# A change to a kernel

A Trainium2 kernel in raw Bass. Each change is traced through the code before it is run; then its result is given, and at the end why.

## The inputs

From the reference program:

~~~python
D_MODEL = 2048
BATCH = 1
SEQ = 256
DEPTH = 1
GRID_W = 64
CTX_LEN = 256
EPS = 1e-6
MLA_HEADS = 8
MLA_NOPE = 128
MLA_ROPE = 64
MLA_V = 128
MLA_Q_RANK = 512
MLA_KV_RANK = 512
MLA_SCALE = (MLA_NOPE + MLA_ROPE) ** -0.5
ROPE_BASE = 10000.0
NA_HEADS = 4
NA_HEAD_DIM = 128
NA_KH = 8
NA_KW = 16
NA_SCALE = NA_HEAD_DIM ** -0.5
FN_GROUPS = 4
FN_CH = 128
MLA_WIDTH = MLA_HEADS * MLA_V
NA_WIDTH = NA_HEADS * NA_HEAD_DIM
FN_WIDTH = FN_GROUPS * FN_CH
MIX_WIDTH = MLA_WIDTH + NA_WIDTH + FN_WIDTH
IN_SPLITS = (MLA_Q_RANK, MLA_KV_RANK, MLA_ROPE, NA_WIDTH, NA_WIDTH, NA_WIDTH, FN_WIDTH)
IN_COLS = sum(IN_SPLITS)
D_FF = 5632
CONV_W = 3
Q_BLOCK = 128
HEAD_DIM = 64
A_Q_HEADS = 16
A_KV_HEADS = 4
A_GROUP = A_Q_HEADS // A_KV_HEADS
WINDOW = 128
B_HEADS = 16
BLOCK = 128
D_FF_2 = ((8 * D_MODEL // 3 + 255) // 256) * 256
A_Q_W = A_Q_HEADS * HEAD_DIM
A_KV_W = A_KV_HEADS * HEAD_DIM
B_W = B_HEADS * HEAD_DIM
IN_WIDTH = sum(IN_SPLITS_2)
_drawn_inputs = setup_inputs
def setup_inputs(seed=0):
    out = dict(first_inputs(seed))
    for name, value in second_inputs(seed + 1).items():
        if name != "x":
            out[name + "_2"] = value
    return out
def setup_inputs(seed=0):
    import zlib
    import numpy as np
    out = dict(_drawn_inputs(seed))
    spreads = {}
    factors = {'g_attn': 7.577,
     'g_ffn': 3.292,
     'g_q': 8.0,
     'g_kv': 8.0,
     'na_rpb': 8.0,
     'conv_b': 4.058,
     'norm_mix_g_2': 5.144,
     'sink_logits_2': 17.777,
     'norm_ffn_g_2': 4.065,
     'norm_final_g_2': 7.653}
    for name, (base, spread) in spreads.items():
        noise = np.random.default_rng([zlib.crc32(name.encode()), seed]).standard_normal(out[name].shape)
        drawn = base * np.exp(spread * noise) if base else spread * noise
        out[name] = __import__('jax').numpy.asarray(drawn.astype(out[name].dtype))
    for name, factor in factors.items():
        out[name] = (out[name] * factor).astype(out[name].dtype)
    return out
~~~

## The kernel

This version passes the check below. Parts that the changes do not touch are left out, as marked.

~~~python
from contextlib import ExitStack
import numpy as np
import concourse.bass as bass
from concourse import mybir
F32 = mybir.dt.float32
F32R = mybir.dt.float32r
ALU = mybir.AluOpType
ACT = mybir.ActivationFunctionType
AX_X = mybir.AxisListType.X
P = 128
D = 2048
T = 256
KT = D // P
FF = 5632
FT = FF // P
R = 4
RR = 6
LEAD = R
LAG = 2
# ... lines 20 to 25 stand in the diff
RT = RANK // P
MLA_SCALE = (NOPE + ROPE) ** -0.5
NA_H, NA_ROWS, GRID_W, NA_KH, NA_KW = 4, 4, 64, 8, 16
# ... lines 29 to 41 left out
                  ("sink", 2 * A_H), ("eps", 1)):
    _vec(_name, _n)
NV = VEC["_n"]
# ... lines 45 to 56 stand in the diff
               ("bra", 16), ("brb", 16), ("out2", 4 * CPG), ("up2", 22 * CPG), ("down2", 2 * FT)):
    _stage(_s, _n)
# ... lines 59 to 66 stand in the diff
    for _i in range(sum(q[0] == _s for q in CHUNKS)):
        EXTRA[AT[(_s, _i)]] = _per
for _c in (AT[("uqn", 1)], AT[("uqn", 3)], AT[("uqr", 1)]):
    EXTRA[_c] = 1
_i = 0
while sum(EXTRA.values()) < 96:
    EXTRA[AT[("out", 2 * _i)]] = 1
    _i += 1
for _j in range(8):
    for _i in (2, 5, 8, 11):
        EXTRA[AT[("up", 2 * CPG * _j + _i)]] = 1
# ... lines 78 to 84 stand in the diff
POS = {q: i for i, q in enumerate(SEQ)}
FIRST_EXTRA = {}
_n = 0
for _c in range(N_CHUNKS):
    FIRST_EXTRA[_c] = _n
    _n += EXTRA.get(_c, 0)
# ... lines 91 to 109 left out
for _i, (_s, _n) in enumerate((("ffn", KT), ("fin", KT), ("mix2", KT), ("ffn2", KT), ("fin2", KT))):
    NORM[_s] = (_t, 0, _i, _n)
    _t += 0 if _s == "fin" else _n
def host_tables():
    f = np.float32
    n = ROPE // 4
    freqs = (f(10000.0) ** (-np.arange(n, dtype=f) / f(n))).astype(f)
# ... lines 117 to 119 left out
    for half, where in enumerate((pos // GRID_W, pos % GRID_W)):
# ... lines 121 to 125 left out
    rope = np.zeros((P, 2 * T + P), f)
    for s in range(2):
        rope[s * ROPE:(s + 1) * ROPE, 0:T] = np.cos(ang)
# ... lines 129 to 135 stand in the diff
    cl = np.concatenate([np.cos(angl), np.sin(angl)], axis=1)
    c = np.arange(P)
    angc = 2 * np.pi * ((c[:, None] * c[None, :]) % P) / P
# ... lines 139 to 151 left out
    return dict(base_tab=base, rope_tab=rope, dft_tab=dft, na_mask=na_mask, stick_tab=stick, dist_tab=dist)
def two_blocks(nc, stream, cvec_d, c_bc_d, vecs_d, xc_d, x_d, rpb, w_fnet, base_tab, rope_tab, dft_tab, na_mask,
               stick_tab, dist_tab, outT):
    ctx = ExitStack()
    with ctx:
        def sem(name):
            return ctx.enter_context(nc.semaphore(name))
        top = [-(-nc.sbuf_base // 32) * 32]
        def place(name, shape, dt=F32, at=None):
            size = 4 * int(np.prod(shape[1:]))
            if at is None:
                at = top[0]
                top[0] += -(-size // 32) * 32
            assert at + size <= nc.sbuf_usable_end, (name, at + size - nc.sbuf_usable_end)
            return nc.alloc_sbuf_tensor_at(name, shape, dt, offset=at), at
        K1 = 1024
        raw, _ = place("raw", [P, RR, CH])
        hi, _ = place("hi", [P, R, CH], F32R)
        lo, _ = place("lo", [P, R, CH], F32R)
# ... lines 171 to 181 stand in the diff
        late_part, _ = place("late_part", [P, 4 * KT, 2])
        late, _ = place("late", [P, 4 * KT])
        ffn_gain, _ = place("ffn_gain", [P, KT])
        mask, _ = place("mask", [P, GRID_W])
        std, std_at = place("std", [P, T])
        rinv, _ = place("rinv", [P, 2, T])
        small, _ = place("small", [P, 8 * 24])
# ... lines 189 to 194 left out
        both, _ = place("both", [P, KT, 2, 2, T], F32R, both_at)
        holes, _ = place("holes", [P, 2 * KT, 2, T], F32, both_at)
        xc, _ = place("xc", [P, KT, 2, T], at=reg + 32 * K1)
        kn, _ = place("kn", [P, NA_H, 2, T], at=reg + 32 * K1)
        vn, _ = place("vn", [P, 4, GW], at=reg + 40 * K1)
        cqn, _ = place("cqn", [P, RT, 2, T], F32R, reg + 48 * K1)
        qn, _ = place("qn", [P, NA_H, T], at=reg + 48 * K1)
        f_sb, _ = place("f_sb", [P, 2, GW], at=reg + 52 * K1)
        bias, _ = place("bias", [P, NA_H, 2, T], at=reg + 56 * K1)
        ckvn, _ = place("ckvn", [P, RT, 2, 2 * T], F32R, reg + 64 * K1)
        prob, _ = place("prob", [P, 2, 2, 2 * T], at=reg + 64 * K1)
        probT, _ = place("probT", [P, 2, 4, T], at=reg + 72 * K1)
        c_bc, _ = place("c_bc", [P, D], at=reg + 80 * K1)
        qnope, _ = place("qnope", [P, MLA_H, T], at=home)
        qrope, _ = place("qrope", [P, MLA_H // 2, T], at=home + 8 * K1)
        kre, _ = place("kre", [P, 2, T], at=home + 12 * K1)
        kro, _ = place("kro", [P, 2, T], at=home + 14 * K1)
        dft, _ = place("dft", [P, 4 * T], at=tmp_at)
        dft_c, _ = place("dft_c", [P, 2 * P], at=std_at)
        wfn, _ = place("wfn", [P, FN_G, P], at=rope_at)
        uv, _ = place("uv", [P, FN_G, 2 * T], at=reg + 88 * K1)
        spec, _ = place("spec", [P, FN_G, T], at=reg + 52 * K1)
        of_raw, _ = place("of_raw", [P, FN_G, T], at=reg + 88 * K1)
        hid, _ = place("hid", [P, FT, 2, T], F32R, reg)
        sq_acc, _ = place("sq_acc", [P, 2, 2, T], at=reg + 88 * K1)
        sq_slot, _ = place("sq_slot", [P, 2, 2, T], at=reg + 92 * K1)
        gate, _ = place("gate", [P, 4, T], at=reg + 88 * K1)
        val, _ = place("val", [P, 4, T], at=reg + 92 * K1)
        qa, _ = place("qa", [P, PAIRS, T], at=reg)
        ka, _ = place("ka", [P, 2, T], at=reg + 8 * K1)
        va, _ = place("va", [P, 2, A_KV * HD], at=reg + 10 * K1)
        qkb, _ = place("qkb", [P, 2 * PAIRS, T], at=reg + 12 * K1)
        vb, _ = place("vb", [P, 2, B_H * HD], at=reg + 28 * K1)
        gates, _ = place("gates", [P, 2 * KT, T], at=reg + 36 * K1)
        W3 = 3 * P
        sa, _ = place("sa", [P, 2, 2, W3], at=reg + 68 * K1)
        saT, _ = place("saT", [P, 2, 2, W3], at=reg + 74 * K1)
        sp_, _ = place("sp_", [P, 2, 2, W3], at=reg + 80 * K1)
        zb, _ = place("zb", [P, 3, 2, W3], at=reg + 86 * K1)
        lnb, _ = place("lnb", [P, 2, W3], at=tmp_at)
        dist, _ = place("dist", [P, 2 * P], at=reg + 95 * K1)
        stick, _ = place("stick", [P, 4 * P], at=rope_at)
        pair2, _ = place("pair2", [P, KT, 2, T], F32R, reg)
        ps = ctx.enter_context(nc.psum_tensor("ps", [P, 8, 512], F32))
# ... lines 239 to 249 left out
        landed = [sem(f"landed{i}") for i in range(RR)]
        s_c, s_cbc, s_vecs, s_base, s_rope = sem("c_landed"), sem("cbc_landed"), sem("vecs_landed"), sem("base_landed"), sem("rope_landed")
        s_xc = [sem(f"xc_landed{i}") for i in range(4)]
# ... lines 253 to 259 stand in the diff
        late_sum, late_mod, late_gain = sem("late_sum"), sem("late_mod"), sem("late_gain")
        zeroed = sem("zeroed")
        c_sq, c_added, cq_hi, cq_lo, ckv_hi, ckv_lo = (sem("c_sq"), sem("c_added"), sem("cq_hi"), sem("cq_lo"),
# ... lines 263 to 296 left out
        def raw_of(p):
            return raw[:, p % RR, :]
        def split_view(part, c, k, n):
            return part[:, c % R, 0:k * n].rearrange("p (k n) -> p k n", k=k)
        def split_hi(e, a, b):
            for c in range(a, min(b, N_CHUNKS)):
                p = POS[("weights", c)]
                e.wait_ge(landed[p % RR], 16 * (p // RR + 1))
                if c >= R:
                    e.wait_ge(weights_used, c - R + 1)
                if CHUNKS[c][0] == "kr":
                    src = raw_of(p)[:, 0:CH // 2].rearrange("p (k n) -> p k n", n=ROPE)
                    dst = hi[:, c % R, :].rearrange("p (k j n) -> p k j n", j=2, n=ROPE)
                    e.activation(dst[:, :, 0], src, ACT.Copy)
                    e.activation(dst[:, :, 1], src, ACT.Copy).then_inc(hi_ready, 1)
                else:
                    e.activation(hi[:, c % R, :], raw_of(p), ACT.Copy).then_inc(hi_ready, 1)
        def split_lo(e, a, b):
            for c in range(a, min(b, N_CHUNKS)):
                p = POS[("weights", c)]
                e.wait_ge(hi_ready, c + 1)
                if CHUNKS[c][0] == "kr":
                    src = raw_of(p)[:, 0:CH // 2].rearrange("p (k n) -> p k n", n=ROPE)
                    dst = lo[:, c % R, :].rearrange("p (k j n) -> p k j n", j=2, n=ROPE)
                    top_ = hi[:, c % R, :].rearrange("p (k j n) -> p k j n", j=2, n=ROPE)
                    e.tensor_tensor(dst[:, :, 0], src, top_[:, :, 0].bitcast(F32), ALU.subtract)
                    e.tensor_tensor(dst[:, :, 1], src, top_[:, :, 1].bitcast(F32), ALU.subtract).then_inc(lo_ready, 1)
                else:
                    e.tensor_tensor(lo[:, c % R, :], raw_of(p), hi[:, c % R, :].bitcast(F32), ALU.subtract)\
                        .then_inc(lo_ready, 1)
                for i in range(FIRST_EXTRA[c], FIRST_EXTRA[c] + EXTRA.get(c, 0)):
                    late_dot(e, i)
        def late_dot(e, i):
            p = POS[("extra", i)]
            e.wait_ge(landed[p % RR], 16 * (p // RR + 1))
            if i == 0:
                e.wait_ge(c_ready, 1)
# ... lines 334 to 336 left out
        def late_bias(e, which):
# ... lines 338 to 340 left out
            e.tensor_tensor(late[:, a:b], late_part[:, a:b, 0], late_part[:, a:b, 1], ALU.add).then_inc(late_sum, 1)
            e.wait_ge(late_sum, n)
            e.tensor_tensor(late[:, a:b], late[:, a:b], vec("b_late", a, b - a), ALU.add).then_inc(late_mod, 1)
            e.wait_ge(late_mod, n)
        def group(e, c0, n_chunks, kpc, w, jobs, need=None):
            for ch in range(n_chunks):
                c = c0 + ch
                e.wait_ge(lo_ready, c + 1)
                for k in range(kpc):
# ... lines 350 to 352 left out
                    last = jobs(kt, split_view(hi, c, kpc, w)[:, k], split_view(lo, c, kpc, w)[:, k],
                                kt == 0, kt == n_chunks * kpc - 1)
                last.then_inc(weights_used, 1)
# ... lines 356 to 374 left out
        def _(e):
            e.dma_start(cvec[:], cvec_d).then_inc(s_c, 16)
            e.dma_start(base[:], base_tab).then_inc(s_base, 16)
# ... lines 378 to 384 stand in the diff
                if SEQ[p][0] == "weights" and CHUNKS[SEQ[p][1]][0] == "kr":
                    e.dma_start(raw_of(p)[:, 0:CH // 2], stream[p, :, 0:CH // 2]).then_inc(landed[p % RR], 16)
                else:
                    e.dma_start(raw_of(p), stream[p]).then_inc(landed[p % RR], 16)
            for i in range(4):
                e.dma_start(xc[:, 4 * i:4 * i + 4], xc_d[:, 4 * i:4 * i + 4]).then_inc(s_xc[i], 16)
# ... lines 391 to 397 left out
            for p in range(48, len(SEQ)):
# ... lines 399 to 407 left out
        def square(e, n, src, scale=None):
            if n >= 2:
                e.wait_ge(sq_added, n - 1)
            if scale is None:
                e.activation(sq_slot[:, n % 2], src, ACT.Square).then_inc(sq_piece, 1)
            else:
                e.activation(sq_slot[:, n % 2, 0], src[:, 0], ACT.Square, scale=scale[:, 0:1])
                e.activation(sq_slot[:, n % 2, 1], src[:, 1], ACT.Square, scale=scale[:, 1:2]).then_inc(sq_piece, 1)
        def add_square(e, n, acc, first, apart=1):
            e.wait_ge(sq_piece, n + 1)
            if first:
                e.tensor_copy(acc, sq_slot[:, n % 2]).then_inc(sq_added, 1)
            else:
                e.wait_ge(sq_added, n + 1 - apart)
                e.tensor_tensor(acc, acc, sq_slot[:, n % 2], ALU.add).then_inc(sq_added, 1)
# ... lines 423 to 439 left out
        def norm_scale(e, name, t, src, g, slot=0, out=None):
# ... lines 441 to 454 left out
        def norm_hi_part(e, name, shift=None):
            for t in range(KT):
                if t:
                    next_split(e, name, t - 1, split_hi)
                e.wait_ge(scaled, NORM[name][0] + t + 1)
                b = 0.0 if shift is None else shift(t)
                e.activation(pair[:, t, 0, :], tmp[:, t % 4, :], ACT.Copy if shift is None else ACT.Identity, bias=b)\
                    .then_inc(norm_hi, 1)
            next_split(e, name, KT - 1, split_hi)
        def norm_lo_part(e, name, t, shift=None):
            e.wait_ge(norm_hi, PAIRED[name] + t + 1)
            h = pair[:, t, 0, :].bitcast(F32)
            if shift is None:
                e.tensor_tensor(pair[:, t, 1, :], tmp[:, t % 4, :], h, ALU.subtract).then_inc(norm_lo, 1)
            else:
                e.scalar_tensor_tensor(out=pair[:, t, 1, :], in0=tmp[:, t % 4, :], scalar=shift(t), in1=h,
                                       op0=ALU.add, op1=ALU.subtract).then_inc(norm_lo, 1)
        def norm_apply(e, name, g, shift=None):
            for t in range(KT + 2):
# ... lines 474 to 477 left out
                if t >= 2:
                    norm_lo_part(e, name, t - 2, shift)
                    next_split(e, name, t - 2, split_lo)
        GT1, SH2, SC2, GT2 = (KT * i for i in range(4))
        def shift2(t):
            return late[:, SH2 + t:SH2 + t + 1]
# ... lines 484 to 492 stand in the diff
                    e.wait_ge(xc_lo, kt - 1)
                e.tensor_tensor(tmp[:, 2 * (kt % 2):2 * (kt % 2) + 2, :], xc[:, kt], rinv[:], ALU.mult)\
                    .then_inc(xc_scaled, 1)
            e.wait_ge(c_sq, 2)
            e.tensor_tensor(sq_acc[:, 0], sq_slot[:, 0], sq_slot[:, 1], ALU.add).then_inc(c_added, 1)
            for m in range(1, RT):
                e.wait_ge(c_sq, 2 + m + 1)
                e.wait_ge(c_added, m)
                e.tensor_tensor(sq_acc[:, 1], sq_acc[:, 1], sq_slot[:, (m - 1) % 2], ALU.add).then_inc(c_added, 1)
# ... lines 502 to 515 stand in the diff
                e.wait_ge(gain_ready, kt + 1)
                for v in range(2):
                    e.activation(t[:, v, :], t[:, v, :], ACT.Identity, bias=first_mod[:, kt, 2 + v:3 + v],
                                 scale=first_gain[:, kt, v:v + 1]).then_inc(xc_mod, 1)
                e.wait_ge(xc_mod, 2 * kt + 2)
# ... lines 521 to 548 stand in the diff
            e.wait_ge(weights_used, AT[("a", KT - 1)] + 1)
            for b in range(2):
                e.activation(sq_slot[:, b], by_two(ps[:, b, :]), ACT.Square).then_inc(c_sq, 1)
                for i in range(2):
                    e.activation(cqn[:, 2 * b + i, 0, :], half(b, i), ACT.Copy, scale=vec("g_q", 2 * b + i))\
                        .then_inc(cq_hi, 1)
            for m in range(RT):
# ... lines 556 to 559 left out
                dst = sq_acc[:, 1] if m == 0 else sq_slot[:, (m - 1) % 2]
                e.activation(dst, by_two(ps[:, 2 + m, :]), ACT.Square).then_inc(c_sq, 1)
                e.activation(ckvn[:, m, 0, :], ps[:, 2 + m, :], ACT.Copy, scale=vec("g_kv", m)).then_inc(ckv_hi, 1)
            def upto(a, stage, n):
                b = BASE[stage] + n + LEAD
                split_hi(e, a, b)
                return b
            e.wait_ge(weights_used, AT[("kr", 1)] + 1)
            e.wait_ge(zeroed, 2)
            e.wait_ge(xc_lo, KT)
            e.activation(tmp[:, 0, :], half(6, 0), ACT.Copy).then_inc(kr_copied, 1)
            e.activation(kre[0:64, 1, :], ps[0:64, 6, T:2 * T], ACT.Copy).then_inc(kr_copied, 1)
            e.activation(kro[64:P, 1, :], ps[64:P, 6, T:2 * T], ACT.Copy).then_inc(kr_copied, 1)
            at = upto(at, "kn", CPG - 1)
            e.wait_ge(weights_used, BASE["kn"] + CPG)
            for m in range(4):
                e.activation(kn[:, m], by_two(ps[:, (7, 0, 1, 2)[m], :]), ACT.Copy).then_inc(kn_copied, 1)
# ... lines 577 to 586 left out
            e.wait_ge(weights_used, BASE["vn"] + CPG)
            for tt in range(4):
                e.activation(vn[:, tt, :], ps[:, 3 + tt, :], ACT.Copy).then_inc(vn_copied, 1)
            for r in range(NA_ROWS):
                a0 = NA_KH - 1 - r
                src = rpb[:, :, a0:a0 + NA_ROWS, :].rearrange("w h a c -> w h (a c)")
                e.dma_start(bias[(r % 2) * GRID_W:(r % 2 + 1) * GRID_W, :, r // 2, :], src).then_inc(s_bias, 16)
            e.dma_start(mask[:], na_mask).then_inc(s_bias, 16)
            at = upto(at, "ukv", 2)
            for gg in range(2):
                e.wait_ge(weights_used, BASE["ukv"] + 2 * (gg + 1))
# ... lines 598 to 610 left out
            for n in range(N + 2):
                h, t = n // 2, n % 2
                if n == 2 * CPG:
                    e.wait_ge(weights_used, BASE["qn"] + CPG)
                    e.activation(qn[:, 0:2, :], by_two(ps[:, 1, :]), ACT.Copy).then_inc(qn_copied, 1)
                    e.activation(qn[:, 2:4, :], by_two(ps[:, 2, :]), ACT.Copy).then_inc(qn_copied, 1)
                if n < N:
# ... lines 618 to 620 left out
                    src = ps[:, 3 + n % 3, :] if h < MLA_H else prob[:, h % 2, t, :]
# ... lines 622 to 624 left out
                if n in OM_STEP:
                    for c in OM_STEP[n]:
# ... lines 627 to 629 left out
                        e.activation(pair[:, 2 * c:2 * c + 2, 0, :], qnope[:, 2 * c:2 * c + 2, :], ACT.Copy).then_inc(om_hi, 1)
                if n in (18, 19):
                    c = 2 * (n - 18)
                    e.wait_ge(fn_copied, 2)
                    e.activation(pair[:, HEADS + c:HEADS + c + 2, 0, :], of_raw[:, c:c + 2, :], ACT.Copy).then_inc(of_hi, 1)
                if n < CPG:
                    at = upto(at, "f", n + 1)
                elif n < 2 * CPG:
                    if n == CPG:
                        e.wait_ge(weights_used, BASE["f"] + CPG)
                        for tt in range(2):
                            e.activation(f_sb[:, tt, :], ps[:, 1 + tt, :], ACT.Copy).then_inc(f_copied, 1)
# ... lines 642 to 644 left out
                if n in (9, 10, 11, 12):
                    e.wait_ge(uv_done, n - 8)
                    e.activation(uv[:, n - 9, :], ps[:, 7, :], ACT.Copy).then_inc(uv_copied, 1)
# ... lines 648 to 669 left out
            def onto_x(at, stage, size, squares_of):
# ... lines 671 to 673 left out
                for g in range(4):
                    to = min(b + (g + 1) * size + LEAD + CPG, end - 1)
# ... lines 676 to 736 left out
            for g in range(2):
                for m in range(4):
                    e.wait_ge(sums_ready, SUMS["qa"] + 4 * g + m + 1)
                    e.activation(qa[:, 4 * g + m, :], tmp[:, m, :], ACT.Copy, scale=HD ** -0.5).then_inc(tmp_read, 1)
# ... lines 741 to 745 left out
            e.wait_ge(weights_used, BASE["kva"] + CPG)
            for tt in range(2):
                e.activation(va[:, tt, :], ps[:, 2 + tt, 0:A_KV * HD], ACT.Copy).then_inc(rows_copied, 1)
# ... lines 749 to 751 left out
            e.activation(qkb[:, 0:PAIRS, :], qkb[:, 0:PAIRS, :], ACT.Copy, scale=HD ** -0.5).then_inc(qb_scaled, 1)
            for g in range(2):
                b = BASE["vb"] + g * CPG + LEAD
                split_hi(e, b, b + CPG)
                e.wait_ge(weights_used, BASE["vb"] + (g + 1) * CPG)
                for tt in range(2):
                    e.activation(vb[:, tt, g * GW:(g + 1) * GW], ps[:, 4 + 2 * g + tt, :], ACT.Copy).then_inc(rows_copied, 1)
            e.preload_act_table_set("natural_log_exp_and_others")
            for i in range(PAIRS + 2):
# ... lines 761 to 787 left out
                if 1 <= i <= PAIRS:
# ... lines 789 to 792 left out
                    e.activation(saT[:, n % 2], ps[:, 4:6, 0:W3], ACT.Copy).then_inc(sw_flipc, 1)
# ... lines 794 to 806 left out
                if i < PAIRS:
                    e.wait_ge(weights_used, BASE["gates"] + (i + 1) * CPG)
                    for q in range(2):
                        e.activation(gates[:, 4 * i + 2 * q:4 * i + 2 * q + 2, :].rearrange("p a t -> p (a t)"),
                                     ps[:, 2 * (i % 2) + q, :], ACT.Copy).then_inc(gates_raw, 1)
                for t in O2_AT.get(i, ()):
                    e.wait_ge(o2_raw, 2 * (t % 4) + 2)
                    e.activation(pair[:, 2 * t:2 * t + 2, 0, :], qkb[:, 2 * t:2 * t + 2, :], ACT.Copy).then_inc(o2_hi, 1)
# ... lines 815 to 818 left out
            for g in range(4):
                b = BASE["bra"] + g * 4 + LEAD
                open_gates(g)
                split_hi(e, b, b + 4)
            for g in range(4):
                b = BASE["brb"] + g * 4 + LEAD
                open_gates(4 + g)
                split_hi(e, b, b + 4)
                for m in range(4):
                    t = 4 * g + m
                    e.wait_ge(merged, t + 1)
                    e.activation(pair2[:, t, 0, :], gates[:, t, :], ACT.Copy).then_inc(m_hi, 1)
# ... lines 831 to 833 left out
            ffn("up2", "down2", 1, False)
            onto_x(BASE["down2"] + LEAD + CPG, "down2", FT // 2, resid_squares("down2", SQ["fin2"]))
# ... lines 836 to 844 stand in the diff
                e.wait_ge(mod_ready, kt + 1)
                e.scalar_tensor_tensor(out=first_gain[:, kt], in0=first_mod[:, kt, 0:2], scalar=1.0,
                                       in1=vec("g_attn", kt).to_broadcast([P, 2]), op0=ALU.add, op1=ALU.mult)\
                    .then_inc(gain_ready, 1)
            def first_lo(kt):
# ... lines 850 to 876 stand in the diff
            for m in range(RT):
                e.wait_ge(cq_hi, m + 1 if m % 2 else m + 2)
                e.scalar_tensor_tensor(out=cqn[:, m, 1, :], in0=half(m // 2, m % 2), scalar=vec("g_q", m),
                                       in1=cqn[:, m, 0, :].bitcast(F32), op0=ALU.mult, op1=ALU.subtract).then_inc(cq_lo, 1)
            for m in range(RT):
                e.wait_ge(ckv_hi, m + 1)
                e.scalar_tensor_tensor(out=ckvn[:, m, 1, :], in0=ps[:, 2 + m, :], scalar=vec("g_kv", m),
                                       in1=ckvn[:, m, 0, :].bitcast(F32), op0=ALU.mult, op1=ALU.subtract).then_inc(ckv_lo, 1)
            def upto(a, stage, n):
                b = BASE[stage] + n + LEAD
                split_lo(e, a, b)
# ... lines 888 to 891 left out
            e.tensor_tensor(tmp[:, 1, :], tmp[:, 0, :], cos, ALU.mult).then_inc(kr_mul, 1)
            e.wait_ge(kr_turned, 1)
            e.tensor_tensor(tmp[:, 2, :], half(2, 0), sin, ALU.mult).then_inc(kr_mul, 1)
            e.wait_ge(kr_mul, 2)
            e.tensor_tensor(kre[0:64, 0, :], tmp[0:64, 1, :], tmp[0:64, 2, :], ALU.add).then_inc(kr_roped, 1)
            e.tensor_tensor(kro[64:P, 0, :], tmp[64:P, 1, :], tmp[64:P, 2, :], ALU.add).then_inc(kr_roped, 1)
# ... lines 898 to 905 left out
            for g in range(6):
                if g < 4:
                    e.wait_ge(weights_used, BASE["uqn"] + g + 1)
                    dst = qnope[:, 2 * g:2 * g + 2, :]
                else:
                    e.wait_ge(weights_used, BASE["uqr"] + 2)
                    dst = qrope[:, 2 * (g - 4):2 * (g - 4) + 2, :]
# ... lines 913 to 917 left out
            for g in range(4):
                e.wait_ge(weights_used, BASE["ukn"] + g + 1)
# ... lines 920 to 923 left out
                if g == 1:
                    for b in range(2):
# ... lines 926 to 932 left out
                        e.tensor_tensor(q, q, tmp[:, 2 * b:2 * b + 2, :], ALU.add).then_inc(q_roped, 1)
# ... lines 934 to 936 left out
            for n in range(N + 2):
# ... lines 938 to 978 left out
                if n in OM_STEP:
                    for c in OM_STEP[n]:
                        e.wait_ge(om_hi, OM_ORDER[c])
                        e.tensor_tensor(pair[:, 2 * c:2 * c + 2, 1, :], qnope[:, 2 * c:2 * c + 2, :],
                                        pair[:, 2 * c:2 * c + 2, 0, :].bitcast(F32), ALU.subtract).then_inc(om_lo, 1)
# ... lines 984 to 1004 left out
            def squared(name):
                def add(g):
# ... lines 1007 to 1009 left out
            def onto_x(at, stage, size, gt, end, squared_):
                b = BASE[stage]
                for g in range(4):
                    to = min(b + (g + 1) * size + LEAD, end - 1)
# ... lines 1014 to 1028 left out
            for g in range(4):
                to = min(b + (g + 1) * CPG + LEAD, end - 1)
# ... lines 1031 to 1166 left out
            for i in range(PAIRS + 2):
# ... lines 1168 to 1171 left out
                if i < PAIRS:
# ... lines 1173 to 1175 left out
                    for h in range(2):
                        s = -SLOPES[2 * i + h]
                        o = sa[:, i % 2, h]
                        e.scalar_tensor_tensor(out=o[:, 0:P], in0=dist[:, P:2 * P], scalar=s, in1=ps[:, 4 + h, 0:P],
                                               op0=ALU.mult, op1=ALU.add).then_inc(sw_biased, 1)
                        e.scalar_tensor_tensor(out=o[:, P:W3], in0=dist[:], scalar=s, in1=ps[:, 4 + h, P:W3],
                                               op0=ALU.mult, op1=ALU.add).then_inc(sw_biased, 1)
# ... lines 1183 to 1192 left out
                    e.tensor_tensor(small[:, 132:136], sk, small[:, 144:148], ALU.subtract).then_inc(sw_neg, 1)
# ... lines 1194 to 1196 left out
                if i < PAIRS:
# ... lines 1198 to 1201 left out
                    e.tensor_tensor(zb[:, i % 3], ps[:, 6:8, 0:W3], mk, ALU.add).then_inc(sb_zb, 1)
                lo_of(2)
                if i < PAIRS:
                    e.wait_ge(sw_exps, 5 * (i + 1))
                    e.tensor_tensor(small[:, 148:152], small[:, 140:144], small[:, 128:132], ALU.add).then_inc(sw_sum, 1)
# ... lines 1207 to 1216 left out
                if i < PAIRS:
# ... lines 1218 to 1220 left out
                    e.scalar_tensor_tensor(out=sp_[:, i % 2], in0=zb[:, i % 3], scalar=0.0, in1=lnb[:],
                                           op0=ALU.max, op1=ALU.add).then_inc(sb_sp, 1)
                lo_of(4)
                if 1 <= i <= PAIRS:
                    n = i - 1
                    e.wait_ge(sb_suffix, i)
                    e.tensor_tensor(zb[:, n % 3], zb[:, n % 3], ps[:, 6:8, 0:W3], ALU.subtract).then_inc(sb_d, 1)
# ... lines 1228 to 1230 left out
                for t in O2_AT.get(i, ()):
                    e.wait_ge(o2_hi, t + 1)
                    e.tensor_tensor(pair[:, 2 * t:2 * t + 2, 1, :], qkb[:, 2 * t:2 * t + 2, :],
                                    pair[:, 2 * t:2 * t + 2, 0, :].bitcast(F32), ALU.subtract).then_inc(o2_lo, 1)
            for br, stage in enumerate(("bra", "brb")):
                for g in range(4):
                    b = BASE[stage] + g * 4
                    split_lo(e, b + LEAD, b + LEAD + 4)
                    e.wait_ge(weights_used, b + 4)
                    if br or g:
                        e.wait_ge(gated, 16 * br + 4 * g)
                    for m in range(4):
                        sum_out(4 * (g % 2) + m, tmp[:, m, :])
                    for m in range(4):
# ... lines 1245 to 1247 left out
                        e.tensor_tensor(gates[:, t, :], gates[:, t, :], tmp[:, m, :], ALU.mult).then_inc(gated, 1)
                    if br:
                        for m in range(5):
                            t = 4 * g + m
                            if m < 4:
                                e.wait_ge(gated, 16 + t + 1)
                                e.tensor_tensor(gates[:, t, :], gates[:, t, :], gates[:, 16 + t, :], ALU.add)\
                                    .then_inc(merged, 1)
                            if m:
                                t -= 1
                                e.wait_ge(m_hi, t + 1)
                                e.tensor_tensor(pair2[:, t, 1, :], gates[:, t, :], pair2[:, t, 0, :].bitcast(F32),
                                                ALU.subtract).then_inc(m_lo, 1)
# ... lines 1261 to 1264 left out
            inv_rms(e, "fin2")
            for t in range(KT):
                norm_scale(e, "fin2", t, x[:, t, :], vec("g_final2", t), out=x[:, t, :])
# ... lines 1268 to 1292 stand in the diff
                return three(e, ps[:, bank, :], whi, wlo, both[:, kt, 0].rearrange("p v t -> p (v t)"),
                             both[:, kt, 1].rearrange("p v t -> p (v t)"), kt == 0, kt == KT - 1)
            def in_x(kt, bank, i, whi, wlo):
                return three(e, half(bank, i), whi, wlo, both[:, kt, 0, 0], both[:, kt, 1, 0], kt == 0 and i == 0,
                             kt == KT - 1)
            def first(kt):
                c = AT[("a", kt)]
                e.wait_ge(lo_ready, c + 1)
                e.wait_ge(xc_lo, kt + 1)
                whi, wlo = hi[:, c % R], lo[:, c % R]
# ... lines 1303 to 1308 left out
                r.then_inc(weights_used, 1)
            def rotary(i):
                c = AT[("kr", i)]
                e.wait_ge(lo_ready, c + 1)
                if i == 0:
                    e.wait_ge(mod_rows, KT)
# ... lines 1315 to 1328 stand in the diff
            first(KT - 2)
            rotary(0)
            first(KT - 1)
            rotary(1)
            def kn_jobs(kt, whi, wlo, first_, last):
                for m in range(4):
                    if kt == 0:
                        if m == 0:
                            e.wait_ge(mod_ready, KT)
                        elif m < 3:
# ... lines 1339 to 1355 left out
            def statistics(kt):
                if kt == 8:
# ... lines 1358 to 1363 left out
                    e.matmul(ps[:, 0, :], ones, kv, start=True, stop=True).then_inc(c_stat, 1)
# ... lines 1365 to 1368 left out
                    e.matmul(half(2, 0), rot, tmp[:, 0, :], start=True, stop=True).then_inc(kr_turned, 1)
# ... lines 1370 to 1430 left out
            def score(n):
# ... lines 1432 to 1438 left out
                if h < MLA_H:
# ... lines 1440 to 1444 left out
                    kr = kro if h % 2 else kre
# ... lines 1446 to 1783 left out
            sum_squares(e, 32, sq_acc[:, 0], STAT["ffn2"])
            ffn("up2", "down2", 1, "ffn2", NORM["ffn2"][2] + 1)
            sum_squares(e, 40, sq_acc[:, 0], STAT["fin2"])
_ORDER = ("stream", "cvec", "c_bc", "vecs", "xc", "x", "rpb", "w_fnet", "base_tab", "rope_tab", "dft_tab", "na_mask",
          "stick_tab", "dist_tab")
def toeplitz(rpb):
    wide = np.zeros(rpb.shape[:2] + (2 * GRID_W - 1,), rpb.dtype)
# ... lines 1791 to 1793 left out
def lay_stream(g):
# ... lines 1795 to 1797 left out
    out = np.zeros((len(SEQ), P, CH), np.float32)
# ... lines 1799 to 1805 left out
    qa = w_in2[:, 0:A_H * HD].reshape(D, 2, 2, 4, HD).transpose(0, 1, 3, 2, 4).reshape(D, A_H * HD)
    for p, (kind, i) in enumerate(SEQ):
        if kind == "extra":
# ... lines 1809 to 1815 stand in the diff
        elif s == "a":
            out[p] = rows(w_in, i, 1, (0, 2 * RANK))
        elif s == "kr":
            out[p, :, 0:CH // 2] = rows(w_in, 8 * i, 8, (1024, 1024 + ROPE))
        elif s in ("qn", "kn", "vn", "f"):
            out[p] = plain(w_in, i, CPG, {"qn": 1088, "kn": 1600, "vn": 2112, "f": 2624}[s])
        elif s == "uqn":
            out[p] = rows(w_uq, 0, 4, *((h * nr, h * nr + NOPE) for h in (2 * i, 2 * i + 1)))
        elif s == "uqr":
            out[p] = rows(w_uq, 2 * i, 2, *((h * nr + NOPE, (h + 1) * nr) for h in range(MLA_H)))
        elif s == "ukn":
            out[p] = rows(w_ukv, 0, 4, *((h * nv, h * nv + NOPE) for h in (2 * i, 2 * i + 1)))
        elif s == "ukv":
            out[p] = rows(w_ukv, 2 * (i % 2), 2, *((h * nv + NOPE, (h + 1) * nv) for h in range(4 * (i // 2), 4 * (i // 2) + 4)))
        elif s == "out":
            g_, ch = i // CPG, OUT_K[i % CPG]
            out[p] = rows(g["w_out"][0], 2 * ch, 2, (g_ * GW, (g_ + 1) * GW))
        elif s in ("up", "up2"):
# ... lines 1834 to 1836 left out
        elif s in ("down", "down2"):
            out[p] = plain(w_down if s == "down" else w_down2, i, FT // 2)
        elif s == "qa":
            out[p] = plain(qa, i, CPG)
        elif s in ("kva", "qkb", "vb", "gates"):
            out[p] = plain(w_in2, i, CPG, {"kva": 1024, "qkb": 1536, "vb": 3584, "gates": 4608}[s])
        elif s in ("bra", "brb"):
# ... lines 1844 to 1847 left out
def lay_out(inputs):
# ... lines 1849 to 1873 left out
    out = dict(
        stream=lay_stream(g), cvec=np.stack([cols(g["c"]), cols(g["c_ctx"])], axis=1),
        c_bc=np.broadcast_to(g["c"].reshape(1, D), (P, D)), vecs=vecs,
        xc=np.stack([tiles(g["x"]), tiles(g["ctx"])], axis=2), x=tiles(g["x"]), rpb=toeplitz(g["na_rpb"][0]),
# ... lines 1878 to 1880 left out
def kernel(**inputs):
# ... lines 1882 to 1886 left out
    for name in _ORDER:
        a = np.ascontiguousarray(arrays[name])
        maps[f"in_{name}"] = a
        args.append(nc.dram_tensor(f"in_{name}", a.shape, mybir.dt.from_np(a.dtype), kind="ExternalInput").ap())
    args.append(nc.dram_tensor("outT", (D, T), F32, kind="ExternalOutput").ap())
# ... lines 1892 to 1894 left out
~~~

## The check

Each version is built for the chip and then run in the instruction-level simulator with its race detector on. The run must end, and the outputs must be finite and agree with the reference within bounds. A version can fail by a data race, a semaphore race, a deadlock, NaN or inf, wrong values, a read of memory that it has not written, or a refusal by the build. The simulator fills memory that was never written with NaN and refuses most reads of bytes that still belong to an earlier tile.

## Change 1, to the kernel above

~~~diff
--- before.py
+++ after.py
@@ -20,6 +20,9 @@
 CH = 1024
 GW = 512
 CPG = KT // 2
+QUAD = 32
+POOL_SQ = (2, 5, 8, 11)
+DVE_SQ = [kt for kt in range(KT) if kt not in POOL_SQ]
 EPS = 1e-6
 BIG = 1e30
 MLA_H, NOPE, ROPE, VD, RANK = 8, 128, 64, 128, 512
@@ -45,12 +48,8 @@
 CHUNKS = []
 def _stage(name, n):
     CHUNKS.extend((name, i) for i in range(n))
-for _kt in range(KT):
-    for _i in range(4):
-        CHUNKS.append(("mod", 4 * _kt + _i))
-    if LAG <= _kt:
-        CHUNKS.append(("a", _kt - LAG))
-CHUNKS += [("a", KT - 2), ("kr", 0), ("a", KT - 1), ("kr", 1)]
+_stage("a", KT - 1)
+CHUNKS += [("kr", 0), ("a", KT - 1), ("kr", 1)]
 for _s, _n in (("kn", CPG), ("vn", CPG), ("uqn", 4), ("uqr", 2), ("ukn", 4), ("ukv", 4), ("f", CPG), ("qn", CPG),
                ("out", 4 * CPG), ("up", 22 * CPG), ("down", 2 * FT),
                ("qa", 2 * CPG), ("kva", CPG), ("qkb", 4 * CPG), ("vb", 2 * CPG), ("gates", 8 * CPG),
@@ -59,8 +58,6 @@
 N_CHUNKS = len(CHUNKS)
 AT = {q: c for c, q in enumerate(CHUNKS)}
 BASE = {s: AT[(s, 0)] for s in dict.fromkeys(q[0] for q in CHUNKS)}
-def mod_end(kt):
-    return AT[("mod", 4 * kt + 3)]
 N_EXTRA = 2 * 4 * KT
 EXTRA = {AT[("kr", 1)]: 1}
 for _s, _per in (("kn", 2), ("vn", 2), ("ukn", 2), ("ukv", 2), ("qn", 2), ("f", 2)):
@@ -78,7 +75,11 @@
 assert sum(EXTRA.values()) == N_EXTRA
 LATE_BY = {"gt1": 32, "second": 96, "gt2": 128}
 SEQ = []
-for _c in range(N_CHUNKS):
+for _kt in range(KT):
+    SEQ.extend(("mod", 4 * _kt + _i) for _i in range(4))
+    if LAG <= _kt:
+        SEQ.append(("weights", _kt - LAG))
+for _c in range(KT - LAG, N_CHUNKS):
     SEQ.append(("weights", _c))
     for _ in range(EXTRA.get(_c, 0)):
         SEQ.append(("extra", sum(q[0] == "extra" for q in SEQ)))
@@ -129,7 +130,8 @@
         rope[s * ROPE:(s + 1) * ROPE, T:2 * T] = np.sin(ang)
         rope[s * ROPE:(s + 1) * ROPE, 2 * T + s * ROPE:2 * T + (s + 1) * ROPE] = rot
     pick = np.zeros((P, 2), f)
-    pick[0:4] = np.tile(np.eye(2, dtype=f), (2, 1))
+    for j in range(4):
+        pick[QUAD * j:QUAD * j + 2] = np.eye(2, dtype=f)
     base = np.concatenate([np.eye(P, dtype=f), np.ones((P, P), f), pick], axis=1)
     l = np.arange(T)
     angl = 2 * np.pi * ((l[:, None] * l[None, :]) % T) / T
@@ -171,11 +173,10 @@
         x, home = place("x", [P, KT, T])
         tmp, tmp_at = place("tmp", [P, 4, T])
         base, _ = place("base", [P, 2 * P + 2])
-        ident, ones, pick = base[:, 0:P], base[:, P:2 * P], base[0:4, 2 * P:2 * P + 2]
+        ident, ones, pick = base[:, 0:P], base[:, P:2 * P], base[:, 2 * P:2 * P + 2]
         vecs, _ = place("vecs", [P, NV])
         cvec, _ = place("cvec", [P, 2, KT])
-        csil, _ = place("csil", [P, KT, 2])
-        csplit, _ = place("csplit", [P, KT, 4], F32R)
+        csil, _ = place("csil", [P, KT, QUAD])
         mrows, _ = place("mrows", [P, 2, 2 * P])
         first_mod, _ = place("first_mod", [P, KT, 4])
         first_gain, _ = place("first_gain", [P, KT, 2])
@@ -253,7 +254,8 @@
         s_dft, s_bias, s_stick, s_dist = sem("dft_landed"), sem("bias_landed"), sem("stick_landed"), sem("dist_landed")
         x_again, stored = sem("x_again"), sem("stored")
         hi_ready, lo_ready, weights_used, extra_used = sem("hi_ready"), sem("lo_ready"), sem("weights_used"), sem("extra_used")
-        silu_c, c_ready, csplit_hi, csplit_lo = sem("silu_c"), sem("c_ready"), sem("csplit_hi"), sem("csplit_lo")
+        silu_c, c_ready, csil_zeroed, mod_used = sem("silu_c"), sem("c_ready"), sem("csil_zeroed"), sem("mod_used")
+        sqx_pool = sem("sqx_pool")
         sqx_piece, sqx_added, sqx_sum, stdx, rinvx = sem("sqx_piece"), sem("sqx_added"), sem("sqx_sum"), sem("stdx"), sem("rinvx")
         mod_rows, mod_turned, mod_ready, gain_ready = sem("mod_rows"), sem("mod_turned"), sem("mod_ready"), sem("gain_ready")
         xc_scaled, xc_mod, xc_hi, xc_lo = sem("xc_scaled"), sem("xc_mod"), sem("xc_hi"), sem("xc_lo")
@@ -378,7 +380,9 @@
             def load(p):
                 if p >= RR:
                     kind, i = SEQ[p - RR]
-                    if kind == "weights":
+                    if kind == "mod":
+                        e.wait_ge(mod_used, i + 1)
+                    elif kind == "weights":
                         e.wait_ge(lo_ready, i + 1)
                     else:
                         e.wait_ge(extra_used, i + 1)
@@ -484,9 +488,19 @@
         RES = {"out": 0, "down": 16, "out2": 32, "down2": 48}
         @block.gpsimd
         def _(e):
+            e.memset(csil[:], 0.0).then_inc(csil_zeroed, 1)
+            e.wait_ge(csil_zeroed, 1)
             e.memset(kre[64:P, :, :], 0.0).then_inc(zeroed, 1)
             e.memset(kro[0:64, :, :], 0.0).then_inc(zeroed, 1)
             e.wait_ge(zeroed, 2)
+            for j, kt in enumerate(POOL_SQ):
+                e.wait_ge(sqx_piece, kt + 1)
+                src = tmp[:, 2 * (j % 2):2 * (j % 2) + 2, :]
+                if j == 0:
+                    e.tensor_copy(sq_acc[:, 1], src).then_inc(sqx_pool, 1)
+                else:
+                    e.wait_ge(sqx_pool, j)
+                    e.tensor_tensor(sq_acc[:, 1], sq_acc[:, 1], src, ALU.add).then_inc(sqx_pool, 1)
             e.wait_ge(rinvx, 1)
             for kt in range(KT):
                 if kt >= 2:
@@ -502,14 +516,14 @@
         @block.scalar
         def _(e):
             e.wait_ge(s_c, 16)
-            e.activation(csil[:], cvec[:].rearrange("p v t -> p t v"), ACT.Silu).then_inc(silu_c, 1)
-            e.wait_ge(silu_c, 1)
-            e.activation(csplit[:, :, 0:2], csil[:], ACT.Copy).then_inc(csplit_hi, 1)
+            e.wait_ge(csil_zeroed, 1)
+            e.activation(csil[:, :, 0:2], cvec[:].rearrange("p v t -> p t v"), ACT.Silu).then_inc(silu_c, 1)
+            e.preload_act_table_set("sqrt_and_others")
             def rows(kt):
-                e.wait_ge(weights_used, mod_end(kt) + 1)
+                e.wait_ge(mod_used, 4 * kt + 4)
                 if kt >= 2:
                     e.wait_ge(mod_turned, kt - 1)
-                e.activation(mrows[0:4, kt % 2, :], ps[0:4, 6, 0:2 * P], ACT.Copy).then_inc(mod_rows, 1)
+                e.activation(mrows[:, kt % 2, :], ps[:, 6, 0:2 * P], ACT.Copy).then_inc(mod_rows, 1)
             def first_hi(kt):
                 t = tmp[:, 2 * (kt % 2):2 * (kt % 2) + 2, :]
                 e.wait_ge(xc_scaled, kt + 1)
@@ -521,28 +535,33 @@
                 e.activation(both[:, kt, 0], t, ACT.Copy).then_inc(xc_hi, 1)
             for kt in range(KT):
                 e.wait_ge(s_xc[kt // 4], 16)
-                if kt >= 2:
-                    e.wait_ge(sqx_added, kt - 1)
-                e.activation(sq_slot[:, kt % 2], xc[:, kt], ACT.Square).then_inc(sqx_piece, 1)
-            split_hi(e, 0, 2)
+                if kt in POOL_SQ:
+                    j = POOL_SQ.index(kt)
+                    if j >= 2:
+                        e.wait_ge(sqx_pool, j - 1)
+                    dst = tmp[:, 2 * (j % 2):2 * (j % 2) + 2, :]
+                else:
+                    i = DVE_SQ.index(kt)
+                    if i >= 2:
+                        e.wait_ge(sqx_added, i - 1)
+                    dst = sq_slot[:, i % 2]
+                e.activation(dst, xc[:, kt], ACT.Square).then_inc(sqx_piece, 1)
             e.wait_ge(s_vecs, 16)
             e.wait_ge(sqx_sum, 1)
             e.activation(rinv[:].rearrange("p s t -> p (s t)"), ps[:, 5, :], ACT.Sqrt, bias=vec("eps"), scale=1.0 / D)\
                 .then_inc(stdx, 1)
-            at = 2
             for kt in range(KT):
-                to = mod_end(kt) + 4
-                split_hi(e, at, to)
-                at = to
                 rows(kt)
                 if kt:
                     first_hi(kt - 1)
+                if kt >= LAG:
+                    split_hi(e, kt - LAG, kt - LAG + 1)
                 if kt == 11:
                     e.wait_ge(s_cbc, 16)
                     e.activation(c_bc[:], c_bc[:], ACT.Silu).then_inc(c_ready, 1)
-            split_hi(e, at, at + 1)
+            split_hi(e, KT - LAG, KT - LAG + 1)
             first_hi(KT - 1)
-            at += 1
+            at = KT - LAG + 1
             to = BASE["kn"] + 2
             split_hi(e, at, to)
             at = to
@@ -836,9 +855,6 @@
             root(e, "fin2")
         @block.vector
         def _(e):
-            e.wait_ge(csplit_hi, 1)
-            e.tensor_tensor(csplit[:, :, 2:4], csil[:], csplit[:, :, 0:2].bitcast(F32), ALU.subtract)\
-                .then_inc(csplit_lo, 1)
             def modulation(kt):
                 e.wait_ge(mod_turned, kt + 1)
                 e.tensor_tensor(first_mod[:, kt], ps[:, 7, 0:4], vec("b_first", 4 * kt, 4), ALU.add).then_inc(mod_ready, 1)
@@ -850,27 +866,28 @@
                 e.wait_ge(xc_hi, kt + 1)
                 e.tensor_tensor(both[:, kt, 1], tmp[:, 2 * (kt % 2):2 * (kt % 2) + 2, :], both[:, kt, 0].bitcast(F32),
                                 ALU.subtract).then_inc(xc_lo, 1)
-            for kt in range(KT):
+            for i, kt in enumerate(DVE_SQ):
                 e.wait_ge(sqx_piece, kt + 1)
-                if kt == 0:
+                if i == 0:
                     e.tensor_copy(sq_acc[:, 0], sq_slot[:, 0]).then_inc(sqx_added, 1)
                 else:
-                    e.wait_ge(sqx_added, kt)
-                    e.tensor_tensor(sq_acc[:, 0], sq_acc[:, 0], sq_slot[:, kt % 2], ALU.add).then_inc(sqx_added, 1)
-            split_lo(e, 0, 2)
+                    e.wait_ge(sqx_added, i)
+                    e.tensor_tensor(sq_acc[:, 0], sq_acc[:, 0], sq_slot[:, i % 2], ALU.add).then_inc(sqx_added, 1)
+            e.wait_ge(sqx_added, len(DVE_SQ))
+            e.wait_ge(sqx_pool, len(POOL_SQ))
+            e.tensor_tensor(sq_acc[:, 0], sq_acc[:, 0], sq_acc[:, 1], ALU.add).then_inc(sqx_added, 1)
             e.wait_ge(stdx, 1)
             e.reciprocal(rinv[:], rinv[:]).then_inc(rinvx, 1)
-            split_lo(e, 2, 4)
             e.wait_ge(s_vecs, 16)
-            at = 4
             for kt in range(1, KT):
-                split_lo(e, at, mod_end(kt) + 2)
                 modulation(kt - 1)
-                at = mod_end(kt) + 5
-                split_lo(e, mod_end(kt) + 2, at)
+                if kt >= LAG:
+                    split_lo(e, kt - LAG, kt - LAG + 1)
                 first_lo(kt - 1)
             modulation(KT - 1)
+            split_lo(e, KT - LAG, KT - LAG + 1)
             first_lo(KT - 1)
+            at = KT - LAG + 1
             to = BASE["kn"] + 2
             split_lo(e, at, to)
             at = to
@@ -1268,25 +1285,24 @@
         @block.tensor
         def _(e):
             e.wait_ge(s_base, 16)
-            e.wait_ge(csplit_lo, 1)
-            def mod_half(kt, h):
-                for i in (2 * h, 2 * h + 1):
-                    c = AT[("mod", 4 * kt + i)]
-                    e.wait_ge(lo_ready, c + 1)
+            e.wait_ge(silu_c, 1)
+            def modulate(kt):
+                for i in range(4):
+                    p = POS[("mod", 4 * kt + i)]
+                    e.wait_ge(landed[p % RR], 16 * (p // RR + 1))
                     if i == 0 and kt:
                         e.wait_ge(mod_rows, kt)
-                    out = ps[0:4, 6, 0:2 * P]
+                    w = raw_of(p).rearrange("p (k n) -> p k n", k=4)
                     for k in range(4):
-                        q = csplit[:, 4 * i + k, :]
-                        e.matmul(out, q, split_view(hi, c, 4, 2 * P)[:, k], start=(i == 0 and k == 0), stop=False)
-                        m = e.matmul(out, q, split_view(lo, c, 4, 2 * P)[:, k], start=False, stop=(i == 3 and k == 3))
-                    m.then_inc(weights_used, 1)
+                        m = e.matmul(ps[QUAD * k:QUAD * (k + 1), 6, 0:2 * P], csil[:, 4 * i + k, :], w[:, k],
+                                     start=(i == 0), stop=(i == 3))
+                    m.then_inc(mod_used, 1)
             def turn_mod(kt):
                 e.wait_ge(mod_rows, kt + 1)
                 if kt:
                     e.wait_ge(mod_ready, kt)
                 for m in range(2):
-                    r = e.matmul(ps[:, 7, 2 * m:2 * m + 2], mrows[0:4, kt % 2, m * P:(m + 1) * P], pick, start=True,
+                    r = e.matmul(ps[:, 7, 2 * m:2 * m + 2], mrows[:, kt % 2, m * P:(m + 1) * P], pick, start=True,
                                  stop=True)
                 r.then_inc(mod_turned, 1)
             def in_both(kt, bank, whi, wlo):
@@ -1315,14 +1331,12 @@
                 for k in range(8):
                     r = in_both(8 * i + k, 6, split_view(hi, c, 8, P)[:, k], split_view(lo, c, 8, P)[:, k])
                 r.then_inc(weights_used, 1)
-            e.wait_ge(sqx_added, KT)
+            modulate(0)
+            e.wait_ge(sqx_added, len(DVE_SQ) + 1)
             e.matmul(ps[:, 5, :], ones, sq_acc[:, 0].rearrange("p v t -> p (v t)"), start=True, stop=True).then_inc(sqx_sum, 1)
-            mod_half(0, 0)
-            mod_half(0, 1)
             for kt in range(1, KT):
-                mod_half(kt, 0)
+                modulate(kt)
                 turn_mod(kt - 1)
-                mod_half(kt, 1)
                 if kt >= LAG:
                     first(kt - LAG)
             turn_mod(KT - 1)
@@ -1809,7 +1823,7 @@
             t, k = i // 2, i % 2
             out[p] = modT[t * P:(t + 1) * P, k * CH:(k + 1) * CH]
             continue
-        s, i = CHUNKS[i]
+        s, i = (kind, i) if kind == "mod" else CHUNKS[i]
         if s == "mod":
             kt, j = i // 4, i % 4
             out[p] = rows(w_mod, 4 * j, 4, (D + kt * P, D + (kt + 1) * P), (kt * P, (kt + 1) * P))
~~~

### Trace

1. Hunks in order.
- `QUAD`, `POOL_SQ` = (2,5,8,11), `DVE_SQ` = the other 12 tiles.
- "mod" leaves `CHUNKS`: a0..a14 are c = 0..14, kr0 = 15, a15 = 16, kr1 = 17, `BASE["kn"]` = 18. `mod_end` goes.
- `SEQ` interleaves "mod" pieces with weights 0..13.
- `pick` holds eye(2) at rows 0, 32, 64, 96 and is read on 128 partitions.
- `csil` becomes [P,16,32] F32; `csplit` goes.
- Semaphores `csil_zeroed`, `mod_used`, `sqx_pool` are new.
- `load` frees a "mod" slot on `mod_used`.
- GpSimd zeroes `csil` and sums four squares from `tmp` into `sq_acc[:, 1]`.
- ScalarE: Silu into `csil[:, :, 0:2]`; `rows` copies 128 partitions of bank 6; squares go to `tmp` or `sq_slot`; new `split_hi` schedule.
- VectorE: one copy and 11 adds, one final add, new `split_lo` schedule.
- TensorE: `modulate` reads `raw` directly into four quadrants of bank 6.
- `lay_stream` handles kind "mod".

2. `csil`. GpSimd memset, then `csil_zeroed` = 1. ScalarE waits `s_c` 16 and `csil_zeroed` 1, writes columns 0:2, raises `silu_c`. TensorE waits `silu_c` 1, which lies behind the memset. Columns 2:32 are zeros, so every output partition has a written value. Growth: 2048 − 128 − 256 = 1664 bytes; the total cannot be formed, since the placement of `reg` is left out.

3. `modulate` arithmetic. Piece 4kt+j holds `rows(w_mod, 4*j, 4, ...)`: k-tiles 4j..4j+3, 256 columns each, 1024 = CH. Matmul (i,k) takes lhsT `csil[:, 4i+k, :]` [128,32] and rhs `w[:, k]` [128,256], into partitions 32k:32k+32 of bank 6. Both operands are F32 in SBUF. Does `start=(i == 0)` for k = 1 wipe k = 0's group? The Trainium skill, "PSUM — Partial Sum Buffer", says the clear covers the bank only on the quadrants written, and groups in different quadrants are independent. All four are column tiles with one row group. Quadrant k sums tiles k, 4+k, 8+k, 12+k. `turn_mod` contracts 128 partitions of `mrows` against `pick`: out[c, v] = sum over j of mrows[32j+v, c], all 16 tiles; the other rows are 0 × 0. The output start partitions 0, 32, 64, 96 are the tile positions the Trainium skill, "TensorE: Matmul & The Clock Gate", allows; the same page gives matmul completion in program order, so `mod_used` on the k = 3 matmul covers the four.

4. Bank 6. `rows(kt)` waits `mod_used` 4kt+4; `modulate(kt)` at i = 0 waits `mod_rows` kt, so the overwrite follows the copy of kt−1. kt = 15: `mod_used` 64. `rotary(0)` waits `mod_rows` 16 before it reuses the bank. `mrows` slot kt%2 is freed by `mod_turned` kt−1, raised by `turn_mod(kt−2)`.

5. Ring. p 0..7 are mod 0..7; p 8..11 mod 8..11; p 12 is w0; mod kt (kt ≥ 2) starts at 5kt−2, w(kt−2) sits at 5kt+2; w13 at 77, w14 at 78. `load(p)` waits for the consumer of p−6. p = 6 needs `mod_used` 1 (from `modulate(0)`). `modulate(1)` needs p 4..7: `mod_used` 1, 2. `modulate(2)` needs p 8..11: `mod_used` 3..6. w0 (p 12) needs mod6, `mod_used` 7. `modulate(3)`: p 13..16 need mod7..10. w1 (p 17) needs mod11. `modulate(4)`: p 18 needs `lo_ready` 1; p 19..21 need mod12..14. In general the first piece of `modulate(kt)` needs `lo_ready` kt−3, which `first(kt−4)` waited for two trips earlier. w14 (p 78) needs w12's slot, `lo_ready` 13. The first six loads need no wait; the xc loads follow them (the loop bound at lines 378 to 380 is partly left out), and `modulate(0)` depends only on `s_base`, `silu_c` and `landed`, never on xc.

6. Squares. `sqx_piece` is raised by ScalarE alone, in kt order. Run: kt 0 → slot 0, kt 1 → slot 1, kt 2 → `tmp[0:2]`, kt 3 (i = 2) waits `sqx_added` 1, the copy of slot 0, and writes slot 0; kt 4 (i = 3) waits 2; kt 5 → `tmp[2:4]`; kt 8 (j = 2) waits `sqx_pool` 1, the copy out of `tmp[0:2]`; kt 11 (j = 3) waits 2; kt 15 (i = 11) waits 10 and writes slot 1, last read by add i = 9, the tenth increment. VectorE reads slot i%2 after `sqx_piece` kt+1, and chains on `sqx_added` i. GpSimd chains on `sqx_pool` j; shapes `tmp[:, 0:2, :]` and `sq_acc[:, 1]` are both [P,2,256], SBUF only. The final add waits 12 and 4, raises 13; TensorE waits `len(DVE_SQ) + 1` = 13. All 16 tiles are counted once.

7. Later use of `tmp` and `sq_acc[:, 1]`. GpSimd writes `tmp` again after `rinvx` 1. Chain: `sqx_pool` 4 → final add → `sqx_sum` → `stdx` → `rinvx`. ScalarE writes `sq_acc[:, 1]` at m = 0 after `weights_used` 17, far behind `sqx_sum`. `sq_acc` sits at reg+88K..92K, `c_bc` at reg+80K..88K, `xc` at 32K..64K: disjoint. The GpSimd memsets touch different tensors, each with its wait.

8. Cycle test of the main loop. ScalarE trip kt: `rows(kt)`, `first_hi(kt−1)`, `split_hi(kt−2)`. `first_hi(kt−1)` needs `gain_ready` kt from VectorE `modulation(kt−1)`, which needs `mod_turned` kt from `turn_mod(kt−1)`; TensorE issues that after `modulate(kt)`, waiting `mod_rows` kt and `mod_ready` kt−1, both earlier. VectorE trip kt: `split_lo(kt−2)` needs `hi_ready` kt−1, from ScalarE trip kt, which of VectorE's work in this trip needs only `modulation(kt−1)`, already issued. `first_lo(kt−1)` needs `xc_hi` kt, same trip. `xc_scaled` kt needs `xc_lo` kt−2, an earlier trip. TensorE `first(kt−2)` needs `lo_ready` kt−1 and `xc_lo` kt−1. `split_hi(c)` for c ≥ 4 needs `weights_used` c−3, from `first(c−4)`, trip c−2. With kt = 2: `rows(2)` waits `mod_used` 12, `mod_turned` 1; `turn_mod(1)`; `modulation(1)`; `first_hi(1)`; `split_hi(0)`; `split_lo(0)`; `first(0)`. Each wait points backward. ScalarE reaches `rows(0)` only after the Sqrt, and TensorE issues the `sqx_sum` matmul before `modulate(1)` waits `mod_rows` 1.

9. Tail. TensorE: `turn_mod(15)`, `first(14)`, `rotary(0)`, `first(15)`, `rotary(1)` raise `weights_used` in chunk order 14, 15, 16, 17. ScalarE: `split_hi(14)` needs `weights_used` 11; `first_hi(15)`; then chunks 15..19, needing 12..16. Chunk 19 needs `rotary(0)`, which needs `lo_ready` 16 and the `both` tiles 0..7. VectorE: `modulation(15)`, `split_lo(14)`, `first_lo(15)`, chunks 15..19. Extras begin after kr1 (chunk 17) and need `c_ready`, raised at kt = 11. Every chunk from 0 is split once on both engines, so `hi_ready` and `lo_ready` keep c+1.

10. Removed blocks. `csplit_hi` and `csplit_lo` waits go with `csplit`; `silu_c` now gates TensorE. The early `split_hi(0,2)`, `split_lo(0,4)` carried waits only for their own chunks. `s_vecs` and `s_base` waits stay. The table preload follows the Silu and precedes Square and Sqrt; how the builder places the load for the Silu at kt = 11 is not printed.

11. Weighing. No cycle, unordered access or miscount appeared. The riskiest new access is the four-quadrant accumulation in bank 6 with its 128-partition copy, closed by `e.wait_ge(mod_used, 4 * kt + 4)` and `e.wait_ge(mod_rows, kt)`. Residual risks are the SBUF growth, the F32 column-tiled matmul at partition 96, and the unprinted load loop. The version should pass.

Verdict before the run: it passes the check (chance of passing: 77 in 100).

### Result

The version passed the check. It also gave the right result on a Trainium2 chip.

## Why change 1 passed

A near version failed with a data race:

~~~text
RaceCondition: Serialization hazard (Pool instruction with Q7 core 4 writing SBUF partitions 64-79 then Pool instruction with Q7 core 0 writing SBUF partitions 64-79): the earlier instruction is Pool instruction #5 and engine Pool is only synchronized with Pool instructions through #4 when the current instruction issues; two Q7 cores both reading, or both writing, the same 16 SBUF partitions at the same time can corrupt data and hang the Pool engine (seen on trn2 hardware). Make the Pool engine wait for the earlier instruction's completion before it issues the current one.
Earlier instruction:
[cut]
~~~

From that version to this one:

~~~diff
--- before.py
+++ after.py
@@ -490,4 +490,5 @@
         def _(e):
             e.memset(csil[:], 0.0).then_inc(csil_zeroed, 1)
+            e.wait_ge(csil_zeroed, 1)
             e.memset(kre[64:P, :, :], 0.0).then_inc(zeroed, 1)
             e.memset(kro[0:64, :, :], 0.0).then_inc(zeroed, 1)
~~~

The place most easily broken is the head of the GpSimd stream. The new `e.memset(csil[:], 0.0)` starts at partition 0, so core 4 writes partitions 64-79. The next instruction, `e.memset(kre[64:P, :, :], 0.0)`, starts at partition 64, so core 0 writes those same partitions.

The deciding rule comes from the message: two Q7 cores must not both write, or both read, the same 16 partitions at once. That rule is stated per partition group, so different tensors give no protection. The Trainium skill, "GPSIMD Engine Reference", adds that consecutive Pool instructions are no barrier between cores.

`e.wait_ge(csil_zeroed, 1)` between the two memsets keeps it right. The near version lacks only this line and failed with core 4 then core 0 writing partitions 64-79. The instructions are cut from the message, but the core numbers fix the pair: of the printed Pool instructions only the `kre` memset starts at partition 64, and the `csil` memset stands directly before it.

The `kre` and `kro` memsets have no wait between them, here or in the original. They cover partitions 64-127 and 0-63, which are disjoint, and `e.wait_ge(zeroed, 2)` follows both. In the original no full-width Pool write is printed ahead of `kre`.

The trace in hindsight. The pass was forecast without the real risk: step 11 ranks bank 6 riskiest, not the Pool memsets. Steps 5, 6, 8 and 9 carried the forecast, and their semaphore counts recount correctly.

Step 7 is false in "touch different tensors, each with its wait". Different tensors protect nothing here. Only the `csil` memset has its own wait; `kre` and `kro` share `zeroed` 2 and are safe through disjoint partitions.

Step 5 is false in "the xc loads follow them". The `xc` loop stands directly after `def load`, ahead of any call to it. Lines 378 to 380 hold no loop bound either; they are the head of `load` and are printed in the diff.

Steps 2 and 5 rested on left-out lines. The build and the chip run settle the 1664-byte growth and the F32 column tile at partition 96.

To carry over. When a GpSimd compute instruction is added, compare it with its neighbours in the GpSimd stream by start partition. If both write (or both read) the same 16 partitions from different starts, as `csil[:]` and `kre[64:P]` do, check for a wait on the first one's completion, even when the tensors differ.
